# A change to a kernel

A Trainium2 kernel in raw Bass. Each change is traced through the code before it is run; then its result is given, and at the end why.

## The inputs

From the reference program:

~~~python
D_MODEL = 1024
BATCH = 1
SEQ = 1024
DEPTH = 1
DEC_BATCH = 8
DEC_SEQ = 16
PAST_LEN = 256
CHUNK = 64
QBLOCK = 128
HEAD_DIM = 64
N_HEADS = D_MODEL // HEAD_DIM
GROUP_HEADS = N_HEADS // 4
SB_HEADS = GROUP_HEADS
SWA_HEADS = GROUP_HEADS
SWA_KV_HEADS = max(1, SWA_HEADS // 2)
SWA_GROUP = SWA_HEADS // SWA_KV_HEADS
WINDOW = 128
DIFF_HEADS = GROUP_HEADS
DIFF_QK_DIM = HEAD_DIM // 2
FOX_HEADS = GROUP_HEADS
D_FF = 4 * D_MODEL
PLE_DIM = 256
NUM_BUCKETS = 32
MAX_DISTANCE = 128
T5_HEADS = SWA_HEADS + DIFF_HEADS
RMS_EPS = 1e-6
NEG_INF = -1e30
IN_WIDTHS = ((SB_HEADS * HEAD_DIM,) * 3
             + (SWA_HEADS * HEAD_DIM, SWA_KV_HEADS * HEAD_DIM, SWA_KV_HEADS * HEAD_DIM)
             + (DIFF_HEADS * HEAD_DIM,) * 3
             + (FOX_HEADS * HEAD_DIM,) * 3
             + (FOX_HEADS,))
D_IN = sum(IN_WIDTHS)
kernel_name = "hybrid_streaming_encoder_step"
_drawn_inputs = setup_inputs
def setup_inputs(seed: int = 0) -> dict:
    key = jax.random.key(seed)
    ks = jax.random.split(key, 26)
    nrm = lambda k, shape, sc: jax.random.normal(k, shape, jnp.float32) * sc
    wk = min(WINDOW, PAST_LEN)
    return {
        "x_prompt": nrm(ks[0], (BATCH, SEQ, D_MODEL), 1.0),
        "x_sample": nrm(ks[1], (DEC_BATCH, DEC_SEQ, D_MODEL), 1.0),
        "cache_a_kv": nrm(ks[2], (DEPTH, DEC_BATCH, PAST_LEN, 2, SB_HEADS, HEAD_DIM), 1.0),
        "cache_b_kv": nrm(ks[3], (DEPTH, DEC_BATCH, wk, 2, SWA_KV_HEADS, HEAD_DIM), 1.0),
        "cache_c_kv": nrm(ks[4], (DEPTH, DEC_BATCH, PAST_LEN, 2, DIFF_HEADS, HEAD_DIM), 1.0),
        "cache_d_kv": nrm(ks[5], (DEPTH, DEC_BATCH, PAST_LEN, 2, FOX_HEADS, HEAD_DIM), 1.0),
        "cache_d_logf": jax.nn.log_sigmoid(2.0 + nrm(ks[6], (DEPTH, DEC_BATCH, PAST_LEN, FOX_HEADS), 0.5)),
        "p_prompt": nrm(ks[7], (DEPTH, BATCH, SEQ, PLE_DIM), 1.0),
        "p_sample": nrm(ks[8], (DEPTH, DEC_BATCH, DEC_SEQ, PLE_DIM), 1.0),
        "g_attn": 1.0 + nrm(ks[9], (DEPTH, D_MODEL), 0.05),
        "w_in": nrm(ks[10], (DEPTH, D_MODEL, D_IN), D_MODEL ** -0.5),
        "b_f": 2.0 + nrm(ks[11], (DEPTH, FOX_HEADS), 0.1),
        "swa_sinks": nrm(ks[12], (DEPTH, SWA_HEADS), 0.5),
        "lam_q": nrm(ks[13], (DEPTH, 2, DIFF_QK_DIM), 0.1),
        "lam_k": nrm(ks[14], (DEPTH, 2, DIFF_QK_DIM), 0.1),
        "diff_gain": 1.0 + nrm(ks[15], (DEPTH, HEAD_DIM), 0.05),
        "rel_bias": nrm(ks[16], (NUM_BUCKETS, T5_HEADS), 0.1),
        "w_out": nrm(ks[17], (DEPTH, D_MODEL, D_MODEL), D_MODEL ** -0.5),
        "g_mlp": 1.0 + nrm(ks[18], (DEPTH, D_MODEL), 0.05),
        "w_up": nrm(ks[19], (DEPTH, D_MODEL, D_FF), D_MODEL ** -0.5),
        "w_down": nrm(ks[20], (DEPTH, D_FF, D_MODEL), D_FF ** -0.5),
        "w_ple_gate": nrm(ks[21], (DEPTH, D_MODEL, D_MODEL), D_MODEL ** -0.5),
        "w_ple_proj": nrm(ks[22], (DEPTH, PLE_DIM, D_MODEL), PLE_DIM ** -0.5),
        "g_final": 1.0 + nrm(ks[23], (D_MODEL,), 0.05),
    }
def setup_inputs(seed=0):
    import zlib
    import numpy as np
    out = dict(_drawn_inputs(seed))
    spreads = {}
    factors = {'cache_d_logf': 6.569, 'swa_sinks': 8.0, 'lam_q': 3.683, 'lam_k': 6.49, 'diff_gain': 3.221}
    for name, (base, spread) in spreads.items():
        noise = np.random.default_rng([zlib.crc32(name.encode()), seed]).standard_normal(out[name].shape)
        drawn = base * np.exp(spread * noise) if base else spread * noise
        out[name] = __import__('jax').numpy.asarray(drawn.astype(out[name].dtype))
    for name, factor in factors.items():
        out[name] = (out[name] * factor).astype(out[name].dtype)
    return out
~~~

## The kernel

This version passes the check below. Parts that the changes do not touch are left out, as marked.

~~~python
from contextlib import ExitStack
import concourse.bass as bass
from concourse import mybir
F32 = mybir.dt.float32
F32R = mybir.dt.float32r
ALU = mybir.AluOpType
ACT = mybir.ActivationFunctionType
AX = mybir.AxisListType
P = 128
D = 1024
SEQ = 1024
DEC_B, DEC_S, PAST = 8, 16, 256
TILES = (SEQ + DEC_B * DEC_S) // P
SAMPLE = TILES - 1
KD = D // P
HD = 64
# ... lines 17 to 30 left out
C_ID, C_QB, C_SA, C_CA, C_CM, C_BM = 0, 128, 256, 384, 512, 768
C_QH, C_TSA, C_TCA, C_DG, C_BK, C_BK4, C_END = 1024, 1040, 1056, 1072, 1088, 1216, 1248
# ... lines 33 to 35 left out
GROUPS = "ABCD"
DF_COL = 2816
def encoder(nc, i, o):
    with ExitStack() as ctx:
        def sem(name):
            return ctx.enter_context(nc.semaphore(name))
# ... lines 42 to 47 left out
        cst = ctx.enter_context(nc.sbuf_tensor("cst", [P, P], F32))
        ident = cst[:, :]
# ... lines 50 to 56 left out
        def w_load(sp, s, r, src, first=False):
            if not first:
                sp.wait_ge(w_lo, s - RAW + 1)
            sp.dma_start(wraw[:, r, 0:src.shape[-1]], src).then_inc(w_in[r], 16)
        def w_split_hi(s, r, turn, dst, free=None):
# ... lines 62 to 64 left out
            nc.scalar.copy(dst, wraw[:, r, 0:dst.shape[-1]]).then_inc(w_hi, 1)
        def w_split_lo(s, r, dst, hi):
            nc.vector.wait_ge(w_hi, s + 1)
            nc.vector.tensor_tensor(dst, wraw[:, r, 0:dst.shape[-1]], hi, ALU.subtract).then_inc(w_lo, 1)
# ... lines 69 to 86 left out
        def turned_lo(n, t, TP, XH, XL):
            for half in range(2):
                nc.vector.wait_ge(x_hi, 2 * n + half + 1)
                nc.vector.tensor_tensor(XL[:, t, 4 * half:4 * half + 4, :], TP[half][:, :].rearrange("p (k c) -> p k c", k=4),
                                        XH[:, t, 4 * half:4 * half + 4, :], ALU.subtract).then_inc(x_lo, 1)
# ... lines 92 to 96 left out
        msk = both.enter_context(nc.sbuf_tensor("masks", [P, C_END], F32))
        lam = both.enter_context(nc.sbuf_tensor("lam", [P, 4], F32))
        dg = both.enter_context(nc.sbuf_tensor("diff_gain_rows", [P, HD], F32))
        with ExitStack() as mem:
            def sb(name, shape, dt=F32):
                return mem.enter_context(nc.sbuf_tensor(name, shape, dt))
# ... lines 103 to 144 left out
            with nc.Block() as block:
                @block.sync
                def _(sp):
# ... lines 148 to 167 left out
                    sp.dma_start(msk[:, :], i["consts"]).then_inc(z_in, 16)
# ... lines 169 to 178 left out
                    sp.dma_start(o["d_logf_prompt"].rearrange("(t p) h -> p t h", p=P), gl[:, 0:SAMPLE, :]).then_inc(z_out, 16)
                    sp.dma_start(o["d_logf_sample"], gl[:, SAMPLE, :]).then_inc(z_out, 16)
# ... lines 181 to 201 left out
                def _(act):
# ... lines 203 to 209 left out
                    def gates():
# ... lines 211 to 215 left out
                        nc.scalar.activation(ga[:, :, :], ga[:, :, :], ACT.Ln, bias=1.0).then_inc(z_a, 1)
# ... lines 217 to 249 left out
                def _(dve):
                    def scale(t):
                        dve.wait_ge(sq, t + 1)
                        nc.vector.tensor_scalar(ms[:, t:t + 1], ss[:, t:t + 1], 1.0 / D, EPS, ALU.mult, ALU.add).then_inc(ms_d, 1)
# ... lines 254 to 285 left out
                    nc.vector.tensor_tensor(gx[:, :, :], gx[:, :, :], bf[:, :].unsqueeze(1).broadcast_to((P, TILES, 4)), ALU.add).then_inc(z_v, 1)
                    dve.wait_ge(z_v, 1)
                    dve.wait_ge(z_a, 3)
                    nc.vector.scalar_tensor_tensor(gl[:, :, :], gx[:, :, :], 0.0, ga[:, :, :], ALU.min, ALU.subtract).then_inc(z_v, 1)
                    dve.wait_ge(z_v, 2)
                    nc.vector.tensor_tensor(new[:, :, :], msk[:, C_BK4:C_END].rearrange("p (b h) -> p b h", b=DEC_B),
                                            gl[:, SAMPLE, :].unsqueeze(1).broadcast_to((P, DEC_B, 4)), ALU.mult).then_inc(z_v, 1)
# ... lines 293 to 296 left out
                    nc.vector.tensor_copy(fs[:, :], ps[0:32, 0:PAST + DEC_S]).then_inc(z_v, 1)
                    for n, (src, dst) in enumerate(((fp, fps), (fs, fss))):
                        dve.wait_ge(z_v, 6)
                        nc.vector.tensor_tensor_scan(dst[:, :], src[:, :], src[:, :], 0.0, ALU.add, ALU.min).then_inc(z_v, 1)
                    dve.wait_ge(z_v, 8)
                    nc.vector.tensor_tensor(fsb[:, :].rearrange("p (b n) -> p b n", b=DEC_B),
                                            fss[:, PAST:PAST + DEC_S].unsqueeze(1).broadcast_to((32, DEC_B, DEC_S)),
                                            msk[0:32, C_QB:C_QB + P].rearrange("p (b n) -> p b n", b=DEC_B), ALU.mult).then_inc(z_v, 1)
                    nc.vector.tensor_tensor(lp[:, :], lq[:, :], lk[:, :], ALU.mult).then_inc(l_v, 1)
                    dve.wait_ge(l_v, 1)
                    nc.vector.tensor_reduce(lam[:, 0:2], lp[:, :].rearrange("p (m d) -> p m d", m=2), AX.X, ALU.add).then_inc(l_v, 1)
                    dve.wait_ge(l_a, 1)
                    nc.vector.scalar_tensor_tensor(lam[:, 0:1], lam[:, 2:3], LAM_INIT, lam[:, 3:4], ALU.add, ALU.subtract).then_inc(l_v, 1)
# ... lines 310 to 315 left out
                def _(pe):
                    def gate_rows():
# ... lines 318 to 322 left out
                        for u in range(2):
                            nc.tensor.transpose(ps[0:32, u * P:(u + 1) * P], past[:, u, :, :].rearrange("p b h -> p (b h)"), ident)
                        nc.tensor.matmul(ps[0:32, PAST:PAST + DEC_S], new[:, :, :].rearrange("p b h -> p (b h)"),
                                         msk[:, C_DG:C_DG + DEC_S], start=True, stop=True).then_inc(z_pe, 1)
                    def gate_columns():
                        pe.wait_ge(z_v, 8)
                        for t in range(SAMPLE):
                            nc.tensor.transpose(pc[:, 4 * t:4 * t + 4], fps[:, t * P:(t + 1) * P], ident[0:4, 0:4])
                        pe.wait_ge(z_v, 9)
                        nc.tensor.matmul(pc[:, 4 * SAMPLE:4 * TILES], fsb[:, :], msk[0:32, C_QH:C_QH + 4], start=True, stop=True).then_inc(z_pe, 1)
# ... lines 333 to 391 left out
        with ExitStack() as mem:
            def sb(name, shape, dt=F32):
                return mem.enter_context(nc.sbuf_tensor(name, shape, dt))
# ... lines 395 to 397 left out
            kc = sb("k_cache_rows", [P, 16, HD])
            vr, vc = sb("v_rows", [P, 2, TILES, HD]), sb("v_cache_rows", [P, 2, 16, HD])
            tw = sb("rows_twice", [P, TW, 4, 2 * HD])
            qt = sb("q_turned", [P, 2, SEQ], F32R)
            kt = [sb(f"k_turned_{n}", [P, 2, SEQ], F32R) for n in ("hi", "lo")]
            ks = [sb(f"k_sample_turned_{n}", [P, 2, DEC_B, PAST + DEC_S], F32R) for n in ("hi", "lo")]
            qz = sb("q_sample_spread", [P, 2, DEC_B * (P + DEC_S)], F32R)
            bi = sb("bias_prompt", [P, 2, 2 * P])
            bs = sb("bias_sample", [P, 2, PAST + DEC_S])
            fq = sb("gates_of_queries", [P, 2, TILES])
            hs = sb("head_scalar", [P, 2])
            nhs = sb("head_scalar_negated", [P, 2])
            pr = [sb(f"probs{x}", [P, W]) for x in range(4)]
            cs = [sb(f"log_weights{x}", [P, W]) for x in range(2)]
            pt = [sb(f"probs_turned{x}", [P, W]) for x in range(2)]
            bd = sb("new_probs_by_seq", [P, P])
# ... lines 414 to 417 left out
            S = [mem.enter_context(nc.psum_tensor(f"scores{x}", [P, W], F32)) for x in range(2)]
            TB = [mem.enter_context(nc.psum_tensor(f"turns{x}", [P, 512], F32)) for x in range(3)]
            OP = mem.enter_context(nc.psum_tensor("outs", [P, 512], F32))
            a_set, kv_out = sem("att_zeros_set"), sem("kv_rows_out")
            primed_sem = sem("att_primed")
            pe_passed = sem("pe_passed_a_wait")
            NAMES = {
                "rows_k": "load of a head's keys", "rows_q": "of its queries", "rows_c": "of its cached keys", "job_in0": "other loads of the even head", "job_in1": "loads of the odd head",
                "turned": "PE: a bank of transposes is full",
                "read0": "bank 0 is evacuated", "read1": "bank 1", "read2": "bank 2",
                "s_full": "PE: a unit's scores are in PSUM",
                "a_abs": "A: |z|", "a_exp": "A: exp(-|z|)", "a_ln": "A: ln(1 + exp(-|z|))",
                "a_sp": "A: softplus(z)", "a_sum": "A: summed from the newest key back",
                "a_logw": "A: log weights, the scores have been read", "a_ready": "A: weights can be transposed",
                "b_max": "B: negated row maximum without the sink", "m_ready": "B, C, D: a unit's negated row maximum",
                "e_ready": "B, C, D: a unit's exponentials, its scores have been read",
                "b_sink": "B: the sink's exponential",
                "c_recip": "C: 1 / the second map's row sum", "c_lam": "C: the second map's factor",
                "f_gates": "D: the sample's gates, queries less keys", "f_ready": "D: with their mask", "f_scores": "D: scores with gates",
                "twice": "VectorE: rows of keys or queries stand twice",
                "prep_hi": "ScalarE: the high part of turned keys or queries",
                "c_ready": "C: weights can be transposed",
                "bd_ready": "GpSimd: the sample's weights for new keys, spread", "ot_full": "PE: the sample's output, turned",
                "ot_read": "it is in SBUF", "o_full": "PE: a tile's output is in PSUM", "o_read": "it is in SBUF",
                "o_sum": "B: row sum with the sink", "o_recip": "B, C, D: 1 / row sum",
                "n_sq": "C: squared outputs", "n_sum": "C: their sums", "n_mean": "C: mean squares", "n_ln": "C: their logs",
                "n_rstd": "C: 1 / rms", "n_scaled": "C: outputs scaled by it", "n_done": "C: the head's output is normed",
                "bias_near": "B, C: a head's near bias with its mask", "bias_ready": "B, C: a head's bias tiles",
                "stored0": "an even head's output is stored", "stored1": "an odd head's",
            }
            q = {name: sem("att_" + name) for name in NAMES}
            JOBS = [(g, e) for g in GROUPS for e in range(2)]
            NT = TILES * len(JOBS)
            def group(i):
                return JOBS[i // TILES][0]
            def odd(i):
                return JOBS[i // TILES][1]
            def is_sample(i):
                return i % TILES == SAMPLE
            def cached(g):
                return 1 if g == "B" else 2
            def gated(i):
                return group(i) == "D" and not is_sample(i)
            def keys(i):
                n = P * (i % TILES + 1)
                if is_sample(i):
                    return P * cached(group(i)) + DEC_S
                return min(n, 2 * P) if group(i) == "B" else n
            def blocks(i):
                return cached(group(i)) + 1 if is_sample(i) else keys(i) // P
            def first_block(i):
                return i % TILES - keys(i) // P + 1
            UNITS = [(i, m) for i in range(NT) for m in range(2 if group(i) == "C" else 1)]
            UNIT = {u: n for n, u in enumerate(UNITS)}
# ... lines 472 to 475 left out
            def prep_chunks(job):
                c = cached(JOBS[job][0])
                return [("prep", job, "k", 0), ("prep", job, "k", 4), ("prep", job, "q", 0), ("prep", job, "q", 4), ("prep", job, "m", 0)] + \
                    [("prep", job, "c", x) for x in range(0, DEC_B * c, 4)]
            ORDER, AFTER = prep_chunks(0), {}
            for i_ in range(NT):
                ORDER += [("tile", i_, b) for b in range(0, blocks(i_), 4)]
# ... lines 483 to 489 stand in the diff
            PREP_LIST, PREPS = list(PREP), len(PREP)
            def loads(g):
                return {"A": 2, "B": 12, "C": 12, "D": 4 + DEC_B}[g]
            per = {**{n: 16 * len(JOBS) for n in ("rows_k", "rows_q", "rows_c")}, "job_in0": 16 * sum(map(loads, GROUPS)), "turned": len(ORDER), "s_full": len(UNITS),
                   "b_max": 2 * TILES, "m_ready": len(UNITS) - 2 * TILES, "e_ready": len(UNITS) - 2 * TILES,
                   "bd_ready": len(JOBS), "ot_full": len(JOBS), "ot_read": len(JOBS), "o_full": NT, "o_read": NT,
                   "o_sum": 2 * TILES, "b_sink": 2 * TILES, "o_recip": 6 * TILES, "prep_hi": PREPS, "twice": PREPS,
                   "f_gates": 2, "f_ready": 2, "f_scores": 2 * SAMPLE, "bias_near": 4, "bias_ready": 4,
                   "stored0": 16 * 4, "stored1": 16 * 4}
            per["job_in1"] = per["job_in0"]
            per.update({f"read{x}": len(range(x, len(ORDER), 3)) for x in range(3)})
            per.update({n: 2 * TILES for n in NAMES if n[:2] in ("a_", "c_")})
            per.update({n: 2 for n in NAMES if n[:2] == "n_"})
            assert set(per) == set(NAMES)
            turn_of = {"j": 0}
            def at(name, k):
                return (NT if name == "o_full" else 1) + per[name] * turn_of["j"] + k
# ... lines 507 to 516 left out
            def wait_weights(eng, i):
                g = group(i)
                if g in "AC":
                    name = "a_ready" if g == "A" else "c_ready"
# ... lines 521 to 532 left out
            def job_loaded(eng, job):
                e = JOBS[job][1]
                eng.wait_ge(q[f"job_in{e}"], at(f"job_in{e}", 16 * sum(loads(JOBS[x][0]) for x in range(e, job + 1, 2))))
            def banks(i, scalar):
                every = list(range(0, blocks(i), 4))
                by_scalar = every if group(i) != "A" else every[:-1]
# ... lines 539 to 546 left out
            def scale(g):
                return 32 ** -0.5 if g == "C" else HD ** -0.5
            def low_rows(g):
                return (slice(32, 64), slice(96, 128)) if g == "C" else (slice(HD, 2 * HD),)
            def by_sequence(ap):
                return ap.rearrange("p (b n) -> p b n", b=DEC_B)
            def spread(e):
                return qz[:, e, :].rearrange("p (b c) -> p b c", b=DEC_B)[:, :, 0:DEC_S]
            def new_keys(ks_part, job):
                c = cached(JOBS[job][0])
                return ks_part[:, JOBS[job][1], :, P * c:P * c + DEC_S]
            def past_keys(ks_part, job, x):
                c = cached(JOBS[job][0])
                return ks_part[:, JOBS[job][1], x // c:x // c + 4 // c, 0:P * c]
            with nc.Block() as block:
                @block.sync
                def _(sp):
                    sp.wait_ge(primed_sem, 1)
                    def body(j):
                        for job, (g, e) in enumerate(JOBS):
                            h = 2 * j + e
                            kvh = j if g == "B" else h
                            cache = i[f"cache_{g.lower()}_kv"]
                            nb = DEC_B * cached(g)
                            vcol = 128 if g == "B" else 256
# ... lines 572 to 576 left out
                            sp.wait_ge(q["twice"], at("twice", PREP[prep_chunks(job - 1)[-1]] + 1 if job else 0))
# ... lines 578 to 583 left out
                            if g in "BC":
                                hb = h + (4 if g == "C" else 0)
                                src = toep[bass.ds(hb, 1), 127:127 + P * (BAND - 1)].rearrange("o (p c) -> (o p) c", p=P)
                                sp.dma_start(bi[:, e, :], src[:, 0:2 * P]).then_inc(done, 16)
                                src = toep[bass.ds(hb, 1), 127:127 + DEC_S * (BAND - 1)].rearrange("o (p c) -> (o p) c", p=DEC_S)
                                for b in range(DEC_B):
                                    sp.dma_start(bs[b * DEC_S:(b + 1) * DEC_S, e, 0:P + DEC_S], src[:, 0:P + DEC_S]).then_inc(done, 16)
                                src = i["rel_bias"][15, bass.ds(hb, 1)] if g == "C" else i["swa_sinks"][bass.ds(h, 1)]
                                sp.dma_start(hs[:, e:e + 1], src.partition_broadcast(P)).then_inc(done, 16)
                            if g == "D":
                                sp.dma_start(cs[e][:, :], fcum_p[bass.ds(h, 1), :].partition_broadcast(P)).then_inc(done, 16)
                                sp.dma_start(fq[:, e, :], fcum_q[bass.ds(h, 1), :, :].rearrange("o p t -> (o p) t")).then_inc(done, 16)
                                for b in range(DEC_B):
                                    own = slice(b * DEC_S, (b + 1) * DEC_S)
                                    sp.dma_start(bs[own, e, :], fcum_s[b, bass.ds(h, 1), :].partition_broadcast(DEC_S)).then_inc(done, 16)
# ... lines 599 to 602 left out
                def _(pool):
# ... lines 604 to 633 left out
                    def body(j):
                        rows_out = list(copies(j))
                        for job in range(len(JOBS)):
# ... lines 637 to 639 left out
                            for dst, src in rows_out[2 * job:2 * job + 2]:
                                nc.gpsimd.dma_start(dst, src).then_inc(kv_out, 16)
# ... lines 642 to 644 left out
                def _(act):
# ... lines 646 to 663 left out
                    def softplus(i):
                        k = tiles_before(i, "A") + 1
# ... lines 666 to 671 left out
                        nc.scalar.activation(b, b, ACT.Ln, bias=1.0).then_inc(q["a_ln"], 1)
                    def stick_weights(i):
                        act.wait_ge(q["a_logw"], at("a_logw", tiles_before(i, "A") + 1))
                        wait_weights_free(act, i)
                        nc.scalar.activation(probs(i)[:, 0:keys(i)], cs[i % 2][:, 0:keys(i)], ACT.Exp).then_inc(q["a_ready"], 1)
                    def exponentials(i):
                        g, x, n = group(i), i % 2, keys(i)
                        for m in range(2 if g == "C" else 1):
                            mx, sm = (24 + 2 * x + m, 28 + 2 * (i % 4) + m) if g == "C" else (x, 8 + i % 4)
# ... lines 681 to 684 left out
                            if g == "B":
                                nc.scalar.activation(st_[:, 12 + i % 4:13 + i % 4], hs[:, odd(i):odd(i) + 1], ACT.Exp,
                                                     bias=st_[:, mx:mx + 1]).then_inc(q["b_sink"], 1)
                            nc.scalar.activation(pr[weight_buffers(i)[m]][:, 0:n], src[:, 0:n], ACT.Exp, bias=st_[:, mx:mx + 1],
# ... lines 689 to 694 left out
                    def store(j, job):
                        g, e = JOBS[job]
                        if g == "C":
# ... lines 698 to 700 left out
                        act.dma_start(heads[:, bass.ds(256 * GROUPS.index(g) + HD * (2 * j + e), HD)].rearrange("(t p) d -> p t d", p=P),
                                      ob[:, e, :, :]).then_inc(q[f"stored{e}"], 16)
                    def body(j):
                        for chunk in prep_chunks(0):
                            prep(chunk)
                        softplus(0)
                        for s in range(NT + 4):
                            if 1 <= s <= NT and group(s - 1) == "A":
# ... lines 709 to 712 left out
                            if g == "C":
                                exponentials(s)
                            if 2 <= s < NT + 2:
                                for chunk in AFTER[s - 2]:
                                    prep(chunk)
                            if g in ("B", "D"):
                                exponentials(s)
                            if s + 1 < NT and group(s + 1) == "A":
                                softplus(s + 1)
                            if 2 <= s < NT + 2 and is_sample(s - 2):
                                act.wait_ge(q["ot_full"], at("ot_full", (s - 2) // TILES + 1))
                                nc.scalar.copy(ot[:, :], OP[0:HD, P:2 * P]).then_inc(q["ot_read"], 1)
                            if s >= 7 and is_sample(s - 7) and group(s - 7) == "C":
                                norm(odd(s - 7))
                            late = 9 if s >= 9 and group(s - 9) == "C" and is_sample(s - 9) else 4
                            if s >= late and is_sample(s - late) and (group(s - late) == "C") == (late == 9):
                                store(j, (s - late) // TILES)
                    heads_loop(act, body)
                    for k in range(RAW):
                        split_hi(B_OUT, k)
                    for e in range(2):
                        act.wait_ge(q[f"stored{e}"], 1 + 2 * per[f"stored{e}"])
                @block.vector
                def _(dve):
                    nc.vector.memset(qz[:, :, :].bitcast(F32), 0.0).then_inc(a_set, 1)
                    dve.wait_ge(a_set, 1)
                    dve.wait_ge(primed_sem, 1)
                    def twice(chunk):
                        _, job, what, x = chunk
                        g, e = JOBS[job]
                        k = PREP[chunk]
                        pieces = [(kr, SAMPLE, 1), (qr, SAMPLE, 1)] if what == "m" else [({"k": kr, "q": qr, "c": kc}[what], x, 4)]
                        if what != "m" and x == 0:
                            dve.wait_ge(q[f"rows_{what}"], at(f"rows_{what}", 16 * (job + 1)))
                        dve.wait_ge(q["turned"], at("turned", WHERE[PREP_LIST[k - TW]] + 1 if k >= TW else 0))
                        d = HD // 2 if g == "C" else HD
# ... lines 749 to 755 left out
                    def prep(chunk):
                        _, job, what, x = chunk
                        g, e = JOBS[job]
# ... lines 759 to 761 left out
                        if what == "k":
                            last = nc.vector.tensor_tensor(kt[1][:, e, x * P:(x + 4) * P], bank[:, :], kt[0][:, e, x * P:(x + 4) * P], ALU.subtract)
                        elif what == "q":
                            for rows_ in low_rows(g):
                                lo = qt[rows_, e, x * P:(x + 4) * P]
                                last = nc.vector.scalar_tensor_tensor(lo, bank[rows_, :], scale(g), lo, ALU.mult, ALU.subtract)
                        elif what == "m":
                            nc.vector.tensor_tensor(new_keys(ks[1], job), by_sequence(bank[:, 0:P]), new_keys(ks[0], job), ALU.subtract)
                            for rows_ in low_rows(g):
                                last = nc.vector.scalar_tensor_tensor(spread(e)[rows_], by_sequence(bank[rows_, P:2 * P]), scale(g),
                                                                      spread(e)[rows_], ALU.mult, ALU.subtract)
                        else:
                            last = nc.vector.tensor_tensor(past_keys(ks[1], job, x), bank[:, :].rearrange("p (b n) -> p b n", b=4 // c),
                                                           past_keys(ks[0], job, x), ALU.subtract)
                        last.then_inc(q[f"read{n % 3}"], 1)
                    def sample_gates(job):
                        e = JOBS[job][1]
                        job_loaded(dve, job)
                        nc.vector.tensor_scalar(bs[:, e, :], bs[:, e, :], fq[:, e, SAMPLE:TILES], -1.0, ALU.subtract, ALU.mult).then_inc(q["f_gates"], 1)
                        dve.wait_ge(q["f_gates"], at("f_gates", e + 1))
                        new = bs[:, e, PAST:PAST + DEC_S]
                        nc.vector.tensor_tensor(new, new, msk[:, C_TCA:C_TCA + DEC_S], ALU.add).then_inc(q["f_ready"], 1)
                    def bias(job):
                        g, e = JOBS[job]
                        k = job - 2 + 1
                        job_loaded(dve, job)
                        m = C_BM if g == "B" else C_CM
                        if g == "B":
                            nc.vector.tensor_scalar(nhs[:, e:e + 1], hs[:, e:e + 1], -1.0, None, ALU.mult).then_inc(q["bias_near"], 1)
                            dve.wait_ge(q["bias_near"], at("bias_near", k))
                            nc.vector.tensor_tensor(bi[:, e, :], bi[:, e, :], msk[:, m:m + 2 * P], ALU.add).then_inc(q["bias_ready"], 1)
                        else:
                            nc.vector.scalar_tensor_tensor(bi[:, e, :], bi[:, e, :], hs[:, e:e + 1], msk[:, m:m + 2 * P],
                                                           ALU.subtract, ALU.add).then_inc(q["bias_near"], 1)
                            nc.vector.tensor_scalar(bs[:, e, 0:P + DEC_S], bs[:, e, 0:P + DEC_S], hs[:, e:e + 1], None, ALU.subtract).then_inc(q["bias_ready"], 1)
                    def stick_breaking(i):
                        n, x, k = keys(i), i % 2, tiles_before(i, "A")
                        b, c, z = pr[weight_buffers(i)[1]][:, 0:n], cs[x][:, 0:n], S[UNIT[(i, 0)] % 2][:, 0:n]
                        dve.wait_ge(q["a_ln"], at("a_ln", k + 1))
                        nc.vector.scalar_tensor_tensor(b, z, 0.0, b, ALU.max, ALU.add).then_inc(q["a_sp"], 1)
                        dve.wait_ge(q["a_sp"], at("a_sp", k + 1))
                        dve.wait_ge(q["a_ready"], at("a_ready", max(k - 1, 0)))
                        nc.vector.tensor_tensor_scan(c[:, ::-1], b[:, ::-1], b[:, ::-1], 0.0, ALU.add, ALU.max).then_inc(q["a_sum"], 1)
                        dve.wait_ge(q["a_sum"], at("a_sum", k + 1))
                        nc.vector.tensor_tensor(c, z, c, ALU.subtract).then_inc(q["a_logw"], 1)
                    def maximum(i):
                        g, x, n = group(i), i % 2, keys(i)
                        for m in range(2 if g == "C" else 1):
                            u = UNIT[(i, m)]
                            col = 24 + 2 * x + m if g == "C" else x
                            dve.wait_ge(q["s_full"], at("s_full", u + 1))
                            src = S[u % 2]
                            if gated(i):
                                wait_weights_free(dve, i)
                                src = probs(i)
                                nc.vector.scalar_tensor_tensor(src[:, 0:n], S[u % 2][:, 0:n], fq[:, odd(i), i % TILES:i % TILES + 1], cs[odd(i)][:, 0:n],
                                                               ALU.add, ALU.subtract).then_inc(q["f_scores"], 1)
                                dve.wait_ge(q["f_scores"], at("f_scores", sum(gated(y) for y in range(i + 1))))
                            if g != "B":
# ... lines 821 to 823 left out
                            dve.wait_ge(q["b_max"], at("b_max", tiles_before(i, "B") + 1))
                            nc.vector.tensor_tensor(st_[:, col:col + 1], st_[:, 40 + i % 4:41 + i % 4], nhs[:, odd(i):odd(i) + 1], ALU.min).then_inc(q["m_ready"], 1)
                    def combine(i):
                        x, n, k = i % 2, keys(i), tiles_before(i, "C") + 1
# ... lines 828 to 834 left out
                        nc.vector.scalar_tensor_tensor(p0, p1, st_[:, 18 + x:19 + x], p0, ALU.mult, ALU.add).then_inc(q["c_ready"], 1)
                    def out(i):
                        g, e, t, x = group(i), odd(i), i % TILES, i % 2
                        dst, src, rsum = ob[:, e, t, :], OP[:, HD * x:HD * (x + 1)], st_[:, 8 + i % 4:9 + i % 4]
# ... lines 839 to 841 left out
                        if g == "A":
                            nc.vector.tensor_copy(dst, src).then_inc(q["o_read"], 1)
                            return
                        if g == "C":
                            rsum = st_[:, 28 + 2 * (i % 4):29 + 2 * (i % 4)]
                        dve.wait_ge(q["e_ready"], unit_at("e_ready", i, 0))
                        if g == "B":
                            nc.vector.tensor_tensor(st_[:, 44 + i % 4:45 + i % 4], rsum, st_[:, 12 + i % 4:13 + i % 4], ALU.add).then_inc(q["o_sum"], 1)
                            dve.wait_ge(q["o_sum"], at("o_sum", tiles_before(i, "B") + 1))
# ... lines 851 to 853 left out
                        nc.vector.tensor_scalar(dst, src, st_[:, 48 + i % 4:49 + i % 4], None, ALU.mult).then_inc(q["o_read"], 1)
                    def norm(e):
                        ssq = st_[:, 52:52 + TILES]
                        dve.wait_ge(q["n_sq"], at("n_sq", e + 1))
                        nc.vector.tensor_reduce(ssq, osq[:, :, :], AX.X, ALU.add).then_inc(q["n_sum"], 1)
                        dve.wait_ge(q["n_sum"], at("n_sum", e + 1))
                        nc.vector.tensor_scalar(ssq, ssq, 1.0 / HD, EPS, ALU.mult, ALU.add).then_inc(q["n_mean"], 1)
                    def body(j):
                        first = prep_chunks(0)
# ... lines 863 to 867 left out
                        for s in range(NT + 4):
                            if s < NT:
                                (stick_breaking if group(s) == "A" else maximum)(s)
                            if 1 <= s <= NT and group(s - 1) == "C":
                                combine(s - 1)
                            if s < NT:
                                for chunk in AFTER[s]:
# ... lines 875 to 877 left out
                            if 2 <= s < NT + 2 and group(s - 2) == "A":
                                evacuate_tile(nc.vector, nc.vector.tensor_copy, s - 2)
                            if 2 <= s < NT + 2:
                                for chunk in AFTER[s - 2]:
                                    prep(chunk)
                            nxt = s // TILES + 1
                            if s % TILES == 6 and nxt < len(JOBS) and JOBS[nxt][0] != "A":
                                (sample_gates if JOBS[nxt][0] == "D" else bias)(nxt)
                            if s >= 6 and is_sample(s - 6) and group(s - 6) == "C":
                                norm(odd(s - 6))
                    heads_loop(dve, body)
                    for k in range(RAW):
                        split_lo(B_OUT, k)
                @block.tensor
                def _(pe):
                    pe.wait_ge(primed_sem, 1)
                    pe.wait_ge(a_set, 1)
                    def carry_wait():
                        pe.sem_inc(pe_passed, 1)
                    def prep(chunk):
                        _, job, what, x = chunk
                        n = WHERE[chunk]
                        bank = TB[n % 3]
                        wait_read(pe, n - 3)
                        pe.wait_ge(q["twice"], at("twice", PREP[chunk] + 1))
                        carry_wait()
                        for y in range(2 if what == "m" else 4):
                            last = nc.tensor.transpose(bank[:, y * P:(y + 1) * P], tw[:, PREP[chunk] % TW, y, :], ident)
                        last.then_inc(q["turned"], 1)
                    def added(i):
                        g, e, n = group(i), odd(i), keys(i)
                        if is_sample(i) and g == "D":
                            return [(0, bs[:, e, :])]
                        if g in "AD":
                            if is_sample(i):
                                return [(n - DEC_S, msk[:, C_TSA:C_TSA + DEC_S])]
                            m = C_SA if g == "A" else C_CA
                            return [(n - P, msk[:, m:m + P])]
                        if is_sample(i):
                            return [(n - P - DEC_S, bs[:, e, 0:P + DEC_S])]
                        w = min(n, 2 * P)
                        if n - w < 512 < n:
                            return [(n - w, bi[:, e, 0:P]), (512, bi[:, e, P:2 * P])]
                        return [(n - w, bi[:, e, 2 * P - w:2 * P])]
                    def scores(i):
                        g, e, t, n, job = group(i), odd(i), i % TILES, keys(i), i // TILES
                        if t == 0:
                            own = [WHERE[c] for c in prep_chunks(job)]
                            for n_ in sorted({n_ % 3: n_ for n_ in sorted(own)}.values()):
                                wait_read(pe, n_)
                            if g in "BC":
                                pe.wait_ge(q["bias_ready"], at("bias_ready", job - 1))
                            if g == "D":
                                pe.wait_ge(q["f_ready"], at("f_ready", e + 1))
                        for m in range(2 if g == "C" else 1):
# ... lines 933 to 935 left out
                            elif group(UNITS[u - 2][0]) == "A":
                                pe.wait_ge(q["a_logw"], at("a_logw", tiles_before(UNITS[u - 2][0], "A") + 1))
                            else:
                                pe.wait_ge(q["e_ready"], unit_at("e_ready", *UNITS[u - 2]))
                            own = slice(HD * m, HD * m + HD) if g == "C" else slice(0, P)
                            dst = S[u % 2]
                            if is_sample(i):
                                w = max(n, 2 * P)
                                for b in range(DEC_B):
                                    for part in range(2):
                                        nc.tensor.matmul(dst[:, 0:w], qz[own, e, P * b:P * (b + 1)], ks[part][own, e, b, 0:w],
                                                         start=(b, part) == (0, 0), stop=False, skip_group_check=True)
                            else:
                                k0 = P * first_block(i)
                                for c in range(0, n, 512):
                                    w = max(min(512, n - c), 2 * P)
                                    for part in range(2):
                                        nc.tensor.matmul(dst[:, c:c + w], qt[own, e, P * t:P * (t + 1)], kt[part][own, e, k0 + c:k0 + c + w],
                                                         start=part == 0, stop=False, skip_group_check=True)
                            for c, mat in added(i):
                                last = nc.tensor.matmul(dst[:, c:c + mat.shape[-1]], ident, mat, start=False, stop=True, skip_group_check=True)
                            last.then_inc(q["s_full"], 1)
                    def turn_tile(i):
                        wait_weights(pe, i)
                        src = probs(i)
                        for b in range(0, blocks(i), 4):
                            n = WHERE[("tile", i, b)]
                            wait_read(pe, n - 3)
                            for y in range(b, min(b + 4, blocks(i))):
                                block_src = src[:, y * P:(y + 1) * P]
                                if is_sample(i) and y == cached(group(i)):
                                    pe.wait_ge(q["bd_ready"], at("bd_ready", i // TILES + 1))
                                    block_src = bd[:, :]
                                last = nc.tensor.transpose(TB[n % 3][:, (y - b) * P:(y - b + 1) * P], block_src, ident)
                            last.then_inc(q["turned"], 1)
                    def values(i):
                        e, nb, c = odd(i), blocks(i), cached(group(i))
                        w = pt[i % 2]
                        dst = OP[:, HD * (i % 2):HD * (i % 2 + 1)]
# ... lines 975 to 979 left out
                        if not is_sample(i):
                            for y in range(nb):
                                last = nc.tensor.matmul(dst, w[:, y * P:(y + 1) * P], vr[:, e, first_block(i) + y, :], start=y == 0, stop=y == nb - 1)
# ... lines 983 to 985 left out
                        nc.tensor.matmul(o_t, vr[:, e, SAMPLE, :], w[:, c * P:(c + 1) * P], start=True, stop=False, skip_group_check=True)
                        for b in range(DEC_B):
                            for y in range(c):
                                last = nc.tensor.matmul(o_t[:, DEC_S * b:DEC_S * (b + 1)], vc[:, e, b * c + y, :],
                                                        w[:, y * P + DEC_S * b:y * P + DEC_S * (b + 1)], start=False,
                                                        stop=(b, y) == (DEC_B - 1, c - 1), skip_group_check=True)
# ... lines 992 to 994 left out
                        nc.tensor.transpose(dst, ot[:, :], ident[0:HD, 0:HD]).then_inc(q["o_full"], 1)
                    def body(j):
                        for chunk in prep_chunks(0):
                            prep(chunk)
                        scores(0)
                        for s in range(NT + 2):
# ... lines 1001 to 1006 left out
                            if 1 <= s <= NT:
                                for chunk in AFTER[s - 1]:
# ... lines 1009 to 1016 left out
        H = XT.enter_context(nc.sbuf_tensor("h_rows", [P, TILES, D], F32))
        h_add = sem("h_added")
        with ExitStack() as mem:
            def sb(name, shape, dt=F32):
                return mem.enter_context(nc.sbuf_tensor(name, shape, dt))
            hr = sb("head_rows_in", [P, 2, D])
            xr = sb("residual_rows", [P, 2, 512])
            hn = sb("h_normed", [P, 2, D])
            gB = sb("g_mlp_rows", [P, D])
# ... lines 1026 to 1033 left out
            with nc.Block() as block:
# ... lines 1035 to 1077 left out
                def _(dve):
                    def add(n):
# ... lines 1080 to 1082 left out
                        nc.vector.tensor_tensor(H[:, t, 512 * half:512 * half + 512], M[n % 3][:, :], xr[:, n % 2, :], ALU.add).then_inc(h_add, 1)
# ... lines 1084 to 1093 left out
                    for t in range(TILES):
# ... lines 1095 to 1098 left out
                        nc.vector.tensor_scalar(sts[:, 1, t:t + 1], sts[:, 0, t:t + 1], 1.0 / D, EPS, ALU.mult, ALU.add).then_inc(mean, 1)
# ... lines 1100 to 1137 left out
        with ExitStack() as mem:
            def sb(name, shape, dt=F32):
                return mem.enter_context(nc.sbuf_tensor(name, shape, dt))
# ... lines 1141 to 1154 left out
            with nc.Block() as block:
# ... lines 1156 to 1204 left out
                def _(dve):
# ... lines 1206 to 1208 left out
                    def hidden_lo(b, t):
                        dve.wait_ge(t_hi, b * TILES + t + 1)
                        nc.vector.tensor_tensor(TL[:, t % 3, :, :], TT[t % 2][:, :].rearrange("p (k c) -> p k c", k=4), TH[:, t % 3, :, :],
                                                ALU.subtract).then_inc(t_lo, 1)
                    def add(b, t):
                        dve.wait_ge(dn_full, b * TILES + t + 1)
                        nc.vector.tensor_tensor(H[:, t, :], DN[t % 2][:, :], H[:, t, :], ALU.add).then_inc(dn_add, 1)
# ... lines 1216 to 1279 left out
        with ExitStack() as mem:
            def sb(name, shape, dt=F32):
                return mem.enter_context(nc.sbuf_tensor(name, shape, dt))
# ... lines 1283 to 1300 left out
            with nc.Block() as block:
# ... lines 1302 to 1348 left out
                def _(dve):
                    def p_turned(n):
                        dve.wait_ge(p_hi, n + 1)
                        nc.vector.tensor_tensor(PTL[:, :, :], PP[:, 0:PLE].rearrange("p (k c) -> p k c", k=KP), PTH[:, :, :], ALU.subtract).then_inc(p_lo, 1)
                    def final(t):
                        dve.wait_ge(sq, t + 1)
                        nc.vector.tensor_scalar(sts[:, 1, t:t + 1], sts[:, 0, t:t + 1], 1.0 / D, EPS, ALU.mult, ALU.add).then_inc(mean, 1)
# ... lines 1356 to 1363 left out
                    for n in range(NH):
# ... lines 1365 to 1375 left out
                        nc.vector.tensor_tensor(hh, hh, sg[:, :], ALU.add).then_inc(h_d, 1)
# ... lines 1377 to 1464 left out
~~~

## The check

Each version is built for the chip and then run in the instruction-level simulator with its race detector on. The run must end, and the outputs must be finite and agree with the reference within bounds. A version can fail by a data race, a semaphore race, a deadlock, NaN or inf, wrong values, a read of memory that it has not written, or a refusal by the build. The simulator fills memory that was never written with NaN and refuses most reads of bytes that still belong to an earlier tile.

## Change 1, to the kernel above

~~~diff
--- before.py
+++ after.py
@@ -483,7 +483,7 @@
                 AFTER[i_] = []
                 nxt, t_ = i_ // TILES + 1, i_ % TILES
                 if nxt < len(JOBS):
-                    C_ = prep_chunks(nxt); A_ = (0, 1, 3, 5, 6, 7, 8, 9, 9, 9); AFTER[i_] = C_[A_[t_]:A_[t_ + 1]]
+                    C_ = prep_chunks(nxt); A_ = (0, 0, 2, 4, 5, 6, 7, 8, 9, 9); AFTER[i_] = C_[A_[t_]:A_[t_ + 1]]
                 ORDER += AFTER[i_]
             WHERE = {c: n for n, c in enumerate(ORDER)}
             PREP = {c: k for k, c in enumerate(c for c in ORDER if c[0] == "prep")}
~~~

### Trace

1. There is one hunk, in the loop that fills `AFTER` and `ORDER`. The cut points `A_` go from (0,1,3,5,6,7,8,9,9,9) to (0,0,2,4,5,6,7,8,9,9). This moves the prep chunks of the next job among the tiles of the current job. It touches `ORDER`, `WHERE`, `PREP`, the `TB` bank choice `n % 3`, and the counts of `turned` and `read0..2`. No shape or buffer size changes.

2. Are all chunks still issued exactly once? `prep_chunks` gives 5 + 4 = 9 chunks for A, C and D (`cached` = 2) and 5 + 2 = 7 for B. The new slices are t0 [], t1 [0,1], t2 [2,3], t3 [4], t4 [5], t5 [6], t6 [7], t7 [8], t8 []. For B the slices at t6 and t7 are empty. Every chunk appears once and in order, so `PREPS` and `len(ORDER)` are unchanged. This closes.

3. New numbering for job 1 (A, odd head). Job 0's preps take n = 0..8. Tile 0 takes 9; tile 1 takes 10, then chunks 11,12; tile 2 takes 13, chunks 14,15; tile 3 takes 16, chunk 17; tile 4 takes 18,19, chunk 20; tile 5 takes 21,22, chunk 23; tile 6 takes 24,25, chunk 26; tile 7 takes 27,28, chunk 8 takes 29; tile 8 takes 30. Chunk 8, `("prep", 1, "c", 12)`, therefore uses bank 29 % 3 = 2 and is that bank's tenth use.

4. Who needs chunk 8? In `scores(i)` at `t == 0`, `own = [WHERE[c] for c in prep_chunks(job)]`, and PE does `wait_read(pe, n_)` for the largest n of each residue. For i = 9, own is 11,12,14,15,17,20,23,26,29. Residue 2 keeps 29 and residue 0 keeps 15. PE must therefore see the read of bank use 29 before the first score of tile 9. The body of `wait_read` is left out; its name, its argument and `per[read x]` make it the count of that use, 10.

5. Who gives that read? VectorE's `prep(chunk)` ends with `last.then_inc(q[f"read{n % 3}"], 1)`. VectorE calls it under `if 2 <= s < NT + 2: for chunk in AFTER[s - 2]`. Chunk 8 is in `AFTER[7]`, so the call comes at s = 9. Earlier in that same step 9 VectorE runs `(stick_breaking if group(s) == "A" else maximum)(s)`, that is, `stick_breaking(9)`.

6. Can `stick_breaking(9)` finish first? It begins with `dve.wait_ge(q["a_ln"], at("a_ln", k + 1))`, k = 9, so 10 logs. The tenth comes from ScalarE's `softplus(9)`, called at s = 8 by `softplus(s + 1)`. It computes from tile 9's scores; its `s_full` wait is in left-out lines, but a log of |z| of tile 9 cannot properly precede `scores(9)`. ScalarE's own `prep` of `AFTER[7]` stands at s = 9, behind `softplus(9)`, so the high part of chunk 8 is also behind it.

7. The ring for job 1: `scores(9)` on PE waits for read 29; read 29 on VectorE stands behind `stick_breaking(9)`; that waits for `softplus(9)`; that needs `scores(9)`. Could a different increment satisfy the wait? Bank 2's next use is n = 32, later than 29, and its evacuation stands later in VectorE's program. No other increment fills the count. The Trainium skill states that VectorE and ScalarE queues are strict FIFO, so neither prep can overtake.

8. Does it rest only on left-out `softplus` lines? The later jobs give the same ring with printed lines. For a C or D job starting at tile i, `maximum(i)` does `dve.wait_ge(q["s_full"], at("s_full", u + 1))`, increment by `scores(i)`, while chunk 8 sits in `AFTER[i - 2]` and its VectorE prep follows `maximum(i)` in step i. The ring has two members there.

9. Compare the old cut points. Chunk 8 was in `AFTER[6]`, so VectorE read it at s = 8, before `stick_breaking(9)`, and ScalarE's prep at s = 8 stands before `softplus(s + 1)` in that step. The margin was exactly one tile, and the change uses it up. For a B job the last chunk, 6, is in `AFTER[i - 4]`, so its distance suffices.

10. PE's own order: the preps of `AFTER[s - 1]` come at s = 8 for chunk 8. Whether `scores(9)` stands before them is in lines 1001 to 1006, left out. If it does, PE blocks itself as well; if not, the ring of step 7 remains.

11. Other effects: `twice(AFTER[s])` on VectorE at s = 7 feeds PE at s = 8, so that side is not short. Bank reuse follows `wait_read(pe, n - 3)` with recomputed n, so no race is shown.

12. Weighing: the ring at the first job boundary does not depend on timing and stops the run before any attention output of the second head. No earlier fault is visible. The forecast is a deadlock.

Verdict before the run: it deadlocks (chance of passing: 3 in 100).

### Result

The version deadlocked.

~~~text
DeadlockException: Deadlock detected!
simulate(): machine quiescent with 8 timeline(s) still parked — deadlock:
  Core 0: ACT waits for PE, PE waits for ACT.
  The program has branches, so an instruction said to be still to come may never run.
  Core 0: ACT is stuck at I-2963 (Activation, kernel.py:668): att_s_full (Sem149) is 10 and must be >= 11. PE I-6631 (Matmult, kernel.py:956) adds 1 on each pass of its loop, and PE is stuck in that loop at I-6892; 89 more instructions would add to it.
  Core 0: PE is stuck at I-6892 (RegisterAlu, just before kernel.py:953): att_read2 (Sem148) is 10 and must be >= 11. ACT I-3310 (TensorCopy, kernel.py:546) would add 1, but comes 164 instructions after I-2963, where ACT is stuck; 53 more instructions would add to it.
  Core 0: PL is stuck at I-2591 (TensorTensor, kernel.py:621): att_a_ready (Sem156) is 9 and must be >= 10. ACT I-2800 (Activation, kernel.py:676) adds 1 on each pass of its loop, and ACT is stuck in that loop at I-2963; 17 more instructions would add to it.
  Core 0: SP is stuck at I-14269 (FusedRegOps, just before kernel.py:582): att_o_full (Sem172) is 78 and must be >= 81. PE I-6666 (Matmult, kernel.py:982) adds 1 on each pass of its loop, and PE is stuck in that loop at I-6892; 71 more instructions would add to it.
  Core 0: DVE is stuck at I-4597 (TensorScalarPtr, kernel.py:801): att_a_ln (Sem152) is 10 and must be >= 11. ACT I-2785 (Activation, kernel.py:672
~~~

## Trying a fix

Steps 3 to 7 found it: PE in `scores` holds `att_read2` 10 and needs 11, the primed one plus use 29's tenth read. ACT's read follows `softplus(9)`, parked on `att_s_full` 10 of 11. The last chunk needs `AFTER[6]`, without pairing chunks in a two-bank tile.

~~~diff
--- before.py
+++ after.py
@@ -484,5 +484,5 @@
                 nxt, t_ = i_ // TILES + 1, i_ % TILES
                 if nxt < len(JOBS):
-                    C_ = prep_chunks(nxt); A_ = (0, 0, 2, 4, 5, 6, 7, 8, 9, 9); AFTER[i_] = C_[A_[t_]:A_[t_ + 1]]
+                    C_ = prep_chunks(nxt); A_ = (0, 0, 2, 4, 6, 7, 8, 9, 9, 9); AFTER[i_] = C_[A_[t_]:A_[t_ + 1]]
                 ORDER += AFTER[i_]
             WHERE = {c: n for n, c in enumerate(ORDER)}
~~~

Chunk 8 returns to `AFTER[6]`, so both its reads stand in step 8, ahead of `softplus(9)` and `stick_breaking(9)`. Chunks 0 to 4 keep their later places. Tile 3 now carries two chunks, but it fills one bank; later tiles carry at most one. The risk is the hidden depth `TW`: chunk 5's slot must not wait for a chunk in `AFTER[2]`. Four slots suffice, and the old schedule likely needed as many. Chance of passing: 88 in 100.

The patched version passed the check.

The pass confirms that the ring is gone, without a run on a chip, and the patch cures it; chunks 5 to 8 give up their delay. "ACT's read" is wrong: for use 29 VectorE's `prep` adds the count. "needs `AFTER[6]`" is too narrow, since an earlier tile also breaks the ring, and the ban on pairing is unproven. "Chunks 0 to 4" is wrong: the change delays 0, 2 and 4 there. The `TW` reasoning guessed at left-out lines.

## Why change 1 failed

The deciding rule comes from the code: a wait on a piece must not stand, on any path, ahead of the work that gives it. VectorE runs the preps of `AFTER[s - 2]` after `stick_breaking(s)` or `maximum(s)`, so the last chunk must lie at least three tiles before the next job's first tile. For the jobs with nine chunks the old cut points kept exactly that distance. The Trainium skill's PSUM page has VectorE and ScalarE queues as strict FIFO, so a chip would hang too (not run).

The trace in hindsight. The forecast was right. Steps 4 to 7 decided it, by the real cause, and hold. One remark in step 1 is false: `PREP` does not change, since it numbers only the prep chunks and their order among themselves stays the same; `ORDER`, `WHERE` and what follows from them move. The forecast does not rest on it. Step 6 rested on the left-out wait in `softplus`, and step 4 on the left-out body of `wait_read`; the message settles both. Step 10's doubt, whether PE's own prep stands after `scores(9)`, rests on left-out lines and stays open. Step 8's ring for C and D jobs was not run in the failing version, as the first boundary stopped the program; the patched version passed those boundaries with chunk 8 one tile earlier.

To carry over. When a change delays prefetch work among pipeline steps, find on each engine the last piece's step and compare it with the first instruction there that waits, directly or through another engine, on the consumer of that piece; the piece must come earlier in program order.
